# A change to a kernel

A Trainium2 kernel in Tile. Each change is traced through the code before it is run; then its result is given, and at the end why.

## The inputs

From the reference program:

~~~python
D_MODEL = 1024
BATCH = 1
SEQ = 128
DEPTH = 2
DEC_BATCH = 1
DEC_SEQ = 1024
PAST_LEN = 128
GRID_W = 64
HEAD_DIM = 64
CONV_CH = D_MODEL // 4
CONV_K = 31
ATTN_W = (D_MODEL - CONV_CH) // 2
GQA_HEADS = ATTN_W // HEAD_DIM
GQA_KV_HEADS = GQA_HEADS // 3
GQA_GROUP = GQA_HEADS // GQA_KV_HEADS
NA_HEADS = ATTN_W // HEAD_DIM
D_FF = 4 * D_MODEL
NA_WIN_R = 8
NA_WIN_C = 16
NA_CB = 16
NA_KC = NA_CB + NA_WIN_C
Q_BLOCK = 128
ROPE_THETA = 10000.0
EPS = 1e-6
NEG_INF = -1e30
kernel_name = 'hybrid_conv_gqa_natten_prefix_dit'
_drawn_inputs = setup_inputs
def setup_inputs(seed: int = 0) -> dict:
    key = jax.random.key(seed)
    ks = jax.random.split(key, 32)
    f32 = jnp.float32
    nrm = lambda k, shape, s: jax.random.normal(k, shape, f32) * s
    D = D_MODEL
    in_w = 2 * CONV_CH + (GQA_HEADS + 2 * GQA_KV_HEADS) * HEAD_DIM + 3 * NA_HEADS * HEAD_DIM
    return {
        'x_prompt': nrm(ks[0], (BATCH, SEQ, D), 1.0),
        'x_sample': nrm(ks[1], (DEC_BATCH, DEC_SEQ, D), 1.0),
        'cache_attn_k': nrm(ks[2], (DEC_BATCH, DEPTH, PAST_LEN, GQA_KV_HEADS, HEAD_DIM), 1.0),
        'cache_attn_v': nrm(ks[3], (DEC_BATCH, DEPTH, PAST_LEN, GQA_KV_HEADS, HEAD_DIM), 1.0),
        'cache_na_k': nrm(ks[4], (DEC_BATCH, DEPTH, PAST_LEN, NA_HEADS, HEAD_DIM), 1.0),
        'cache_na_v': nrm(ks[5], (DEC_BATCH, DEPTH, PAST_LEN, NA_HEADS, HEAD_DIM), 1.0),
        'c': nrm(ks[6], (DEC_BATCH, D), 1.0),
        'c_ctx': nrm(ks[7], (D,), 1.0),
        'ada_w': nrm(ks[8], (DEPTH, D, 6 * D), 0.5 * D ** -0.5),
        'ada_b': nrm(ks[9], (DEPTH, 6 * D), 0.02),
        'norm1_g': 1.0 + nrm(ks[10], (DEPTH, D), 0.05),
        'norm2_g': 1.0 + nrm(ks[11], (DEPTH, D), 0.05),
        'w_in': nrm(ks[12], (DEPTH, D, in_w), D ** -0.5),
        'conv_dw_w': nrm(ks[13], (DEPTH, CONV_K, CONV_CH), CONV_K ** -0.5),
        'conv_dw_b': nrm(ks[14], (DEPTH, CONV_CH), 0.02),
        'conv_ln_g': 1.0 + nrm(ks[15], (DEPTH, CONV_CH), 0.05),
        'conv_ln_b': nrm(ks[16], (DEPTH, CONV_CH), 0.02),
        'attn_q_g': 1.0 + nrm(ks[17], (DEPTH, HEAD_DIM), 0.05),
        'attn_k_g': 1.0 + nrm(ks[18], (DEPTH, HEAD_DIM), 0.05),
        'na_q_g': 1.0 + nrm(ks[19], (DEPTH, HEAD_DIM), 0.05),
        'na_k_g': 1.0 + nrm(ks[20], (DEPTH, HEAD_DIM), 0.05),
        'na_rpb': nrm(ks[21], (DEPTH, NA_HEADS, 2 * NA_WIN_R - 1, 2 * NA_WIN_C - 1), 0.5),
        'w_out': nrm(ks[22], (DEPTH, D, D), D ** -0.5),
        'mlp_w1': nrm(ks[23], (DEPTH, D, D_FF), D ** -0.5),
        'mlp_w2': nrm(ks[24], (DEPTH, D_FF, D), D_FF ** -0.5),
    }
def setup_inputs(seed=0):
    import zlib
    import numpy as np
    out = dict(_drawn_inputs(seed))
    spreads = {}
    factors = {'cache_attn_k': 8.0,
     'cache_attn_v': 8.0,
     'cache_na_k': 4.127,
     'cache_na_v': 3.272,
     'conv_dw_b': 8.0,
     'conv_ln_g': 7.632,
     'conv_ln_b': 8.0,
     'attn_q_g': 8.0,
     'na_q_g': 8.0,
     'na_rpb': 45.872}
    for name, (base, spread) in spreads.items():
        noise = np.random.default_rng([zlib.crc32(name.encode()), seed]).standard_normal(out[name].shape)
        drawn = base * np.exp(spread * noise) if base else spread * noise
        out[name] = __import__('jax').numpy.asarray(drawn.astype(out[name].dtype))
    for name, factor in factors.items():
        out[name] = (out[name] * factor).astype(out[name].dtype)
    return out
~~~

## The kernel

This version passes the check below. Parts that the changes do not touch are left out, as marked.

~~~python
from contextlib import ExitStack
from functools import partial
from itertools import chain
import numpy as np
import concourse.bass as bass
import concourse.tile as tile
from concourse import mybir
from concourse._compat import with_exitstack
from concourse.masks import make_identity
F32 = mybir.dt.float32
F32R = mybir.dt.float32r
ACTF = mybir.ActivationFunctionType
ALU = mybir.AluOpType
AX = mybir.AxisListType
D = 1024
NS = 1024
NP = 128
NT = NS + NP
KT = D // 128
DEPTH = 2
CONV_K = 31
DH = 64
EPS = 1e-6
NEG = -1e30
# ... lines 25 to 31 stand in the diff
CW = NS + 15 + NP
STEPS = {"A5": 1, "VN": 3}
NORM_WAYS = "vmpvmpvm"
def f32(ap):
    return ap.bitcast(F32)
@with_exitstack
def hybrid_step(ctx, tc, I, O, depth=DEPTH):
    nc = tc.nc
    pers = ctx.enter_context(tc.tile_pool(name="pers", bufs=1))
    dram = ctx.enter_context(tc.tile_pool(name="dram", bufs=1, space=bass.MemoryType.DRAM))
# ... lines 42 to 46 left out
        return f"{p}{count[0]}"
    def S(shape, dt=F32, n="s"):
        return pers.tile([128] + list(shape), dt, tag="S", bufs=N_S, name=nm(n))
    def T(shape, dt=F32, n="t"):
        return pers.tile([128] + list(shape), dt, tag="T", bufs=N_T, name=nm(n))
    def U(shape, dt=F32, n="u"):
        return pers.tile([128] + list(shape), dt, tag="U", bufs=N_U, name=nm(n))
# ... lines 54 to 65 stand in the diff
        if si < 2:
            return tuple(c_block(x, kt)[:, si, o:o + n] for x in range(2)) + ((lambda a: a),)
        return tuple(c_block(x, kt)[:, :, 512:HT] for x in range(2)) + ((lambda a: a.rearrange("p (r c) -> p r c", r=2)),)
    def P(n="ps"):
        return psum.tile([128, 512], F32, tag="p", bufs=8, name=nm(n))
    mm = nc.tensor.matmul
    def act(out, in_, func, scale=1.0, bias=0.0, **k):
        nc.scalar.activation(out=out, in_=in_, func=func, scale=scale, bias=bias, **k)
    def acopy(out, in_):
        nc.scalar.copy(out, in_)
    def tt(out, a, b, op, eng=None):
        (eng or nc.vector).tensor_tensor(out=out, in0=a, in1=b, op=op)
    def stt(out, a, s, b, op0, op1):
        nc.vector.scalar_tensor_tensor(out=out, in0=a, scalar=s, in1=b, op0=op0, op1=op1)
    def ts(out, a, s1, op0, s2=None, op1=None):
        k = {} if op1 is None else {"op1": op1}
        nc.vector.tensor_scalar(out=out, in0=a, scalar1=s1, scalar2=s2, op0=op0, **k)
# ... lines 83 to 86 left out
    HA, HF = (nc.alloc_sbuf_tensor_at(n, [128, 16 * NT], dt, offset=ARENA)[:, :] for n, dt in (("HA", F32R), ("HF", F32)))
    silc = pers.tile([128, KT, 2], F32, name="silc")
    vecs, gains, mod, A1, A2 = {}, {}, {}, {}, {}
    for l in range(depth):
        vecs[l] = pers.tile([128, 132], F32, name=f"vecs{l}")
        mod[l] = pers.tile([128, 2, 48], F32, name=f"mod{l}")
        A1[l] = pers.tile([128, 2, KT], F32, name=f"A1_{l}")
# ... lines 94 to 99 stand in the diff
        return vecs[l][:, 0:48]
    def n1g(l):
        return vecs[l][:, 48:56]
    def n2g(l):
        return vecs[l][:, 56:64]
    def dww(l, j, k):
# ... lines 106 to 108 left out
    def load(out, in_, eng=None):
        (eng or nc.sync).dma_start(out=out, in_=in_)
    stores = []
    def store(out, in_):
        stores.append([3, out, in_])
    def flush(every=False):
        for x in stores:
            x[0] -= 1
        while stores and (every or stores[0][0] <= 0):
            _, out, in_ = stores.pop(0)
            load(out, in_)
    def split(raw, hi, lo, eng=None):
        acopy(hi, raw)
        tt(lo, raw, f32(hi), ALU.subtract, eng)
    def rsq_start(q, y, m):
        act(y, q, ACTF.Ln, scale=1.0 / m, bias=eps)
        act(y, y, ACTF.Exp, scale=-0.5)
    def rsq_end(q, y, t, m):
        stt(t, y, -0.5 / m, y, ALU.mult, ALU.mult)
        stt(t, q, EPS * m, t, ALU.add, ALU.mult)
        stt(y, t, 1.5, y, ALU.add, ALU.mult)
    def sigmoid_of(dst, src):
        ts(dst, src, -1.0, ALU.mult, 44.0, ALU.min)
        sigmoid_end(dst)
    def sigmoid_end(dst):
        act(dst, dst, ACTF.Exp)
        act(dst, dst, ACTF.Ln, bias=ones[:, 0:1])
        act(dst, dst, ACTF.Exp, scale=-1.0)
    def modulation(l, groups, first=False):
        todo = [(r, k) for r in groups for k in range(KT)]
        ready = []
        def fetch():
            if todo:
                r, k = todo.pop(0)
                cols = slice(r * 2048, (r + 1) * 2048)
                if first:
                    if k % 2 == 0:
                        o = {0: 0, 2: 12288, 4: 4096, 6: 8192}[k]
                        aw = HF[:, o:o + 4096].rearrange("p (a b) -> p a b", a=2)
# ... lines 148 to 156 left out
        for _ in range(6 if first else 1):
# ... lines 158 to 195 left out
    def modulation_beside(l, rs):
        todo = [(r, k, b) for r in rs for k in range(KT) for b in range(2)]
        ready = []
        def fetch():
            if todo:
                r, k, b = todo.pop(0)
                aw = T([512], n="aw")
                c = r * 1024 + b * 512
                load(aw, I["ada_w"][l, k * 128:(k + 1) * 128, c:c + 512])
                ready.append(aw)
# ... lines 206 to 208 left out
        for r in rs:
            acc = [T([2, 256], n="macc") for _ in range(4)]
            for k in range(KT):
                for b in range(2):
                    aw = ready.pop(0)
                    for j in range(2):
                        x = aw[:, j * 256:(j + 1) * 256]
                        for s in range(2):
                            a = acc[2 * b + j][:, s, :]
                            if k == 0:
                                ts(a, x, silc[:, k, s:s + 1], ALU.mult)
                            else:
                                stt(a, x, silc[:, k, s:s + 1], a, ALU.mult, ALU.add)
# ... lines 222 to 225 left out
            for _ in range(3):
                yield
            for j in range(4):
                mm(ps[32 * j:32 * j + 1, :], ones[:, 0:1], acc[j].rearrange("p s c -> p (s c)"), start=True, stop=True)
            mt = T([512], n="mt")
# ... lines 231 to 236 left out
            for s in range(2):
                tt(mod[l][:, s, r * 8:(r + 1) * 8].rearrange("p (j b) -> p j b", j=4), ptv[:, s, :, :, 0],
                   ada_b(l)[:, r * 8:(r + 1) * 8].rearrange("p (j b) -> p j b", j=4), ALU.add)
                if r in (1, 4):
                    a, g = ((A1, n1g), (A2, n2g))[r == 4]
                    stt(a[l][:, s, :], mod[l][:, s, r * 8:(r + 1) * 8], 1.0, g(l), ALU.add, ALU.mult)
            yield
    def xs(k, si):
        return X[k][:, si, 0:512] if si < 2 else X[k][:, :, 512:HT] if si == 2 else X[k][:, si - 3, 512:HT]
# ... lines 246 to 254 stand in the diff
            if len(self.acc) < 2:
                a = room([self.n], n="nacc")
                act(like(self.si, a), x, ACTF.Square)
                self.acc.append(a)
# ... lines 259 to 265 stand in the diff
            ps = P("psn")
            mm(ps[:, 0:self.n], ones, self.acc[0], start=True, stop=True)
            room = T if self.n > 128 else U
            y = room([self.n], n="rstd")
            rsq_start(ps[:, 0:self.n], y, D)
            yield
            rsq_end(ps[:, 0:self.n], y, room([self.n], n="nt"), D)
            self.rstd_all = y
            self.acc = None
    def norm_out(parts, hi, lo):
        late = None
        for k in range(KT):
            way, jobs, c = NORM_WAYS[k], [], 0
            for si, rb, A, B in parts:
                n = SEGS[si][1]
                t = (T if n > 128 else U)([n], n="nx")
                jobs.append((t, hi[:, k, c:c + n], lo[:, k, c:c + n], xs(k, si), rb, A[:, k:k + 1], B[:, k:k + 1], partial(like, si)))
                c += n
            for t, _, _, x, rb, a, _, see in jobs:
                if way == "p":
                    tt(see(t), x, see(rb), ALU.mult, nc.gpsimd)
                else:
                    stt(see(t), x, a, see(rb), ALU.mult, ALU.mult)
            if late is not None:
                late()
            for t, h, _, _, _, a, b, _ in jobs:
                act(h if way == "v" else t, t, ACTF.Identity, scale=a if way == "p" else 1.0, bias=b)
                if way != "v":
                    acopy(h, t)
            def late(way=way, jobs=jobs):
                for t, h, l, _, _, _, b, _ in jobs:
                    if way == "v":
                        stt(l, t, b, f32(h), ALU.add, ALU.subtract)
                    else:
                        tt(l, t, f32(h), ALU.subtract, nc.gpsimd)
            if k == KT - 1:
                late()
            if k % 2:
                yield
    def run(g):
        for _ in g:
            pass
    def together(*gs):
        for _ in zip(*gs):
            yield
        for g in gs:
            run(g)
    def x_in(si, xt, nrm):
# ... lines 314 to 322 left out
    def prologue(pr):
# ... lines 324 to 344 left out
        norms = [Norm(si) for si in range(3)]
# ... lines 346 to 356 left out
        for _ in range(4):
            next(m0)
        gs = [nrm.rstd() for nrm in norms]
        for _ in range(2):
# ... lines 361 to 363 left out
        for _ in range(2):
            next(m0)
        pr.prep(nc.gpsimd)
        for _ in range(2):
# ... lines 368 to 390 left out
    def head_stats(x, nt):
        n = nt * (x.shape[2] // 64)
        sq = T([nt, x.shape[2]], n="sq")
# ... lines 394 to 408 left out
        L = Layer()
        L.l, L.unit, L.step, L.prepared, L.tabs = l, -1, -1, False, None
        L.dd = {c: dram.tile([128, 9, n * 128], F32, name=f"dd{c}_{l}")
                for c, n in (("A0", 4), ("A1", 4), ("A2", 2), ("A3", 4), ("A4", 4), ("A5", 2))}
        L.dv = {c: dram.tile([128, 9, n * 64], F32, name=f"dv{c}_{l}") for c, n in (("A2", 2), ("A5", 2), ("VN", 4))}
# ... lines 414 to 441 left out
    def post_rope(L, c, t, nt, xn, o):
        parts = [(0, 4, 0)] if c == "A0" else [(0, 2, 0), (128, 2, 1)]
# ... lines 444 to 459 left out
    def post(L, c, t, nt, ps):
        x = ps[:, 0:nt * 256].rearrange("p (t c) -> p t c", t=nt)
        o = T([nt, 256], n="o")
        lo, hi = slice(0, 128), slice(128, 256)
# ... lines 464 to 498 left out
    def tok_group(L, t, nt, w):
        ps = P("pst")
        for u in range(nt):
            o = ps[:, u * 256:(u + 1) * 256]
            for k in range(KT):
                hi, lo = stat(L, t + u, k)
# ... lines 505 to 510 left out
        ps = P("psf")
# ... lines 512 to 519 left out
    def conv_tap(L, j, k):
        cin, acc = L.cin[j], L.acc[j]
# ... lines 522 to 546 left out
    class Projection:
        def __init__(self, L):
            self.L = L
            self.seq = [(c, i) for c in ORDER for i in range(2)]
            self.raws = []
            self.w = {c: [] for c in ORDER}
        def fetch(self):
            if self.seq:
                c, i = self.seq.pop(0)
                raw = S([4, 256], n="wr")
# ... lines 557 to 562 left out
        def prep(self, eng=None):
            if self.raws:
                c, raw = self.raws.pop(0)
                hi, lo = S([4, 256], F32R, n="wh"), S([4, 256], F32R, n="wl")
# ... lines 567 to 571 left out
        def weights(self, c):
# ... lines 573 to 579 left out
        while si not in L.ready:
            next(pre, None)
    def conv_in(L, pr, pre, fill):
        L.cin, L.acc, w = [None, None], [None, None], [None, None]
# ... lines 584 to 592 left out
        for si in range(2):
# ... lines 594 to 621 left out
        L.tabs = next(L.tabs)
# ... lines 623 to 635 left out
    def project(L, pr, pre, fill):
# ... lines 637 to 639 left out
        for c in ORDER[2:]:
            for g, (t, nt) in enumerate(GROUPS):
# ... lines 642 to 644 left out
                two = post(L, c, t, nt, ps)
# ... lines 646 to 662 left out
        L.h = None
        flush(True)
    def conv_all(L):
        yield from conv_taps(L)
        l = L.l
        L.cin = None
        for si, o, n in OFFS:
# ... lines 670 to 675 left out
            for j in range(2):
                a = L.acc[j][:, o:o + n]
                stt(a, ps[:, 0:n], -1.0 / 256.0, a, ALU.mult, ALU.add)
                sq = T([n], n="lsq")
# ... lines 680 to 708 left out
        for si, o, n in OFFS:
# ... lines 710 to 716 left out
        L.acc = None
# ... lines 718 to 720 left out
        ps = P("pstr")
# ... lines 722 to 728 left out
    def kv_load(L, kind, p, ck, cv):
# ... lines 730 to 741 left out
        src = L.dv["A2"] if kind == "ka" else L.dv["A5"] if p == 0 else L.dv["VN"][:, :, (p - 1) * 128:p * 128]
# ... lines 743 to 779 left out
        ps = trans4([t[:, i] for i in range(n)])
# ... lines 781 to 795 left out
    class Direct:
        def __init__(self, L, kt, si, o, kb):
            self.L, self.kt, self.si, self.o, self.kb = L, kt, si, o, kb
# ... lines 799 to 813 left out
        def scores_na(self, qs, t, bias):
# ... lines 815 to 828 left out
            for j in range(2):
# ... lines 830 to 840 left out
                parts = [(p[:, 0:na], pa[:, 0:na], bf[:, d0 * 64:d0 * 64 + na]),
# ... lines 842 to 865 left out
        def transposes(self):
# ... lines 867 to 874 left out
            for g, jobs in enumerate(groups):
# ... lines 876 to 880 left out
                for x, (j, i) in enumerate(jobs):
                    o, n, _ = self.blocks[i]
# ... lines 883 to 911 left out
    def gqa(L):
# ... lines 913 to 981 left out
        def end(u, acc, R):
# ... lines 983 to 996 left out
            chi, clo, _ = c_put(si, 2 + p, 0, 512)
# ... lines 998 to 1007 left out
        ending, late = iter(()), None
        for u, (p, si) in enumerate(units):
# ... lines 1010 to 1012 left out
            acc = P("psacc")
            R = S([2, 512], n="R")
# ... lines 1015 to 1026 left out
            for kt in range(9):
# ... lines 1028 to 1039 left out
                late = partial(pv, kt, acc, pt, kbs, R, pts)
# ... lines 1041 to 1048 left out
        L.pend = ending
# ... lines 1050 to 1105 left out
        L.prepared = True
        yield
        steps = []
        for u, (p, si) in enumerate(units):
# ... lines 1110 to 1139 left out
    def attention(L, proj, fill, op, out):
# ... lines 1141 to 1151 left out
        for i, _ in enumerate(g):
            if i % 2:
                next(tail, None)
            next(fill, None)
            if L.unit == 5 and (not L.prepared or i in (6 * 18 - 5, 6 * 18 - 2)):
                next(n)
        run(tail)
        k = 0
        for _ in n:
            next(L.pend, None)
            next(fill, None)
            if L.step == 24:
                op.begin()
            if L.step > 25:
                for _ in range(2):
                    next(out)
        run(L.pend)
    class OutProj:
        def __init__(self, L):
            self.L = L
            self.raws, self.w = {}, {}
            self.next = 0
        def fetch(self):
            n, l = self.next, self.L.l
            if n < KT:
                X[n] = S([2, HT], n="X")
                load(X[n].rearrange("p t c -> p (t c)"), dx[l][:, n, :])
                r = S([KT, 128], n="wor")
                load(r, I["w_out"][l, :, n * 128:(n + 1) * 128].rearrange("(k p) n -> p k n", p=128))
                self.raws[n] = r
                self.next += 1
        def prep(self, n):
            if n in self.raws:
                self.w[n] = S([KT, 128], F32R, n="woh"), S([KT, 128], F32R, n="wol")
                split(self.raws.pop(n), *self.w[n])
# ... lines 1187 to 1190 left out
    def update(ps, x, g, n):
        stt(x[:, 0:HH], ps[0][:, 0:HH], g[:, 0, n:n + 1], x[:, 0:HH], ALU.mult, ALU.add)
        stt(x[:, HH:512], ps[1][:, 0:512 - HH], g[:, 0, n:n + 1], x[:, HH:512], ALU.mult, ALU.add)
        stt(x[:, 512:HT], ps[1][:, 512 - HH:HH], g[:, 1, n:n + 1], x[:, 512:HT], ALU.mult, ALU.add)
    def three(ps, wh, wl, bh, bl, start, stop):
        for z, (x, y) in enumerate(((wh, bh), (wh, bl), (wl, bh))):
            for h in range(2):
                mm(ps[h][:, 0:HH], x, y[:, h * HH:(h + 1) * HH], start=(start and z == 0), stop=(stop and z == 2), skip_group_check=True)
# ... lines 1199 to 1205 stand in the diff
                n, t = late.pop(0)
                load(dy[l][:, n, t * HT:(t + 1) * HT], X[n][:, t, :])
        def part(n, t):
            ps = [P("pso"), P("pso")]
            for k in range(KT):
                three(ps, w[n][0][:, k, :], w[n][1][:, k, :], c_block(0, k)[:, t, :], c_block(1, k)[:, t, :], k == 0, k == KT - 1)
                yield "begun"
            update(ps, X[n][:, t, :], g1, n)
            norms[t].add(n)
            norms[3 + t].add(n)
            keep()
            late.append((n, t))
            if t:
                w.pop(n)
        for n in range(KT):
            op.prep(n)
            if n == 0:
                yield from part(n, 0)
            op.prep(n + 1)
            if n:
                run(part(n, 0))
            op.fetch()
            if n < 4:
                run(part(n, 1))
        keep()
        g0 = norm2(L, 0, norms)
# ... lines 1232 to 1238 stand in the diff
        run(begin)
        run(g0)
        yield "rest"
        yield from norm2(L, 1, norms)
    OPS = ["B11", "B21", "B22", "T1", "T2", "T3", "T4"]
    ENDS = ("P2", "P4", "P3")
    PRODUCTS = {"P1": ("A11", "B11"), "P2": ("A12", "B21"), "P3": ("S4", "B22"), "P4": ("A22", "T4"),
                "P5": ("S1", "T1"), "P6": ("S2", "T2"), "P7": ("S3", "T3")}
    def ha(o, i, at=HA):
        return at[:, o + i * HT:o + (i + 1) * HT]
    def block(L, b, i):
        x = {"T1": (i, 0), "T3": (i, 1), "T4": (4 + i, 0), "B22": (4 + i, 1)}.get(b)
        lo = L.low[x[0]][:, x[1], :] if x else ha({"B11": 2304, "B21": 6912, "T2": 11520}[b], i)
        if b in ("T3", "T4"):
            return L.hi34[b][i // 2][:, i % 2, :], lo
        return ha({"B11": 0, "B21": 4608, "T2": 9216, "B22": 13824, "T1": 16128}[b], i), lo
    def norm2(L, t, norms):
        l = L.l
        gs = [norms[si].rstd() for si in (t, 3 + t)]
        for _ in range(3):
            for g in gs:
                next(g, None)
            yield
        def modulated(k):
            for s, si in enumerate((t, 3 + t)):
                x = xs(k, si)
                stt(x, x, A2[l][:, s, k:k + 1], norms[si].rstd_all, ALU.mult, ALU.mult)
# ... lines 1266 to 1302 stand in the diff
            self.raw, self.op = {}, {}
        def load1(self, g, names):
            for a in names:
                m, k = int(a[1]) - 1, int(a[2]) - 1
                r = T([4, 128], n="w1r")
                f = 2 * g + m
                load(r, I["mlp_w1"][self.l, k * 512:(k + 1) * 512, f * 128:(f + 1) * 128].rearrange("(k p) n -> p k n", p=128))
                self.raw[g, a] = r
        def sums1(self, g):
# ... lines 1312 to 1321 stand in the diff
            hi = T([4, 128], F32R, n="w1h")
            acopy(hi, r)
            lo = T([4, 128], F32R, n="w1l")
            tt(lo, r, f32(hi), ALU.subtract)
            self.op[g, a] = hi, lo
        def begin(self):
            self.load1(0, ("A11", "A12"))
            yield
            self.load1(1, ("A11", "A12"))
            self.split1(0, "A11")
            self.split1(0, "A12")
            yield
            self.split1(1, "A11")
            self.split1(1, "A12")
    def mlp(L, M, pre, fill, last):
        l = L.l
        g2 = mod[l][:, :, 40:48]
# ... lines 1339 to 1350 stand in the diff
            hi, lo = M.op.pop((g, a))
            for i in range(4):
                bh, bl = block(L, b, i)
                three(ps, hi[:, i, :], lo[:, i, :], bh, bl, begins and i == 0, i == 3 and p in ENDS)
            taken(g, p, ps)
# ... lines 1356 to 1414 stand in the diff
            g, p = seq[x]
            a = PRODUCTS[p][0]
            if (g, a) in M.op:
# ... lines 1418 to 1447 stand in the diff
                    continue
                steps += [(q, p, gi, (0, 1, 2, 3)) for gi in range(8)]
        early = len(steps)
# ... lines 1451 to 1470 stand in the diff
                    load(e, hd[l][OPS.index(PRODUCTS[p][1]), 8 * q + gi:8 * q + gi + 2].rearrange("g p c -> p g c"))
                    inputs[x], inputs[x + 1] = e[:, 0, :], e[:, 1, :]
        def ready2(x):
            if x >= len(steps) or x in weights:
                return
            q, p, gi, ns = steps[x]
            e = inputs.pop(x)
# ... lines 1478 to 1536 stand in the diff
            fetch(x + 4)
            if x < 8:
                X[x] = S([2, HT], n="X")
                load(X[x].rearrange("p t c -> p (t c)"), dy[l][:, x, :])
# ... lines 1541 to 1547 stand in the diff
            for j, n in enumerate(ns):
# ... lines 1549 to 1565 stand in the diff
        o, n = SEGS[si]
        def tokens(x, i):
            if si < 2:
                return x[:, i * 128:(i + 1) * 128]
            u = U([128], n="yu")
            nc.gpsimd.tensor_copy(like(2, u), x)
            return u
        for hh in halves:
            for i in range(n // 128):
                ps = P("psy")
                for k in range(4):
                    nc.tensor.transpose(ps[:, k * 128:(k + 1) * 128], tokens(xs(hh * 4 + k, si), i), ident)
                y = T([512], n="yo")
                (nc.scalar.copy if i % 2 else nc.vector.tensor_copy)(y, ps)
                dst = O["y_prompt"] if si == 2 else O["y_sample"][o + i * 128:o + (i + 1) * 128]
                load(dst[:, hh * 512:(hh + 1) * 512], y)
                yield
    def norm1(L, si, nrm, known=False):
        l = L.l
        if not known:
            yield from nrm.rstd()
        rb = nrm.rstd_all
        L.h = h_views()
        s = 0 if si < 2 else 1
        yield from norm_out([(si, rb, A1[l][:, s], mod[l][:, s, 0:8])], *L.h[si])
        L.ready.add(si)
    def spill(l, t):
        for k in range(KT):
            load(dx[l][:, k, t * HT:(t + 1) * HT], X[k][:, t, :])
    def send(g, x):
        try:
            g.send(x)
        except StopIteration:
            pass
    def begin_layer(l):
        L = make_layer(l)
        L.h, L.ready = {}, set()
        return L
    with tc.manual_schedule():
        L = begin_layer(0)
        pr = Projection(L)
        pre = prologue(pr)
        next(pre)
        fill = modulation(0, [1, 2])
        for l in range(depth):
            last = l == depth - 1
            op, M = OutProj(L), Mlp(l)
            out = out_proj(L, op, M)
            attention(L, project(L, pr, pre, fill), fill, op, out)
            run(fill)
            while next(out) == "begun":
                pass
# ... lines 1618 to 1627 stand in the diff
                nrm = Norm(0)
                for k in range(KT):
                    nrm.add(k)
                    if k % 2:
                        yield
                rstd = nrm.rstd()
# ... lines 1634 to 1642 left out
                run(rstd)
                yield
                for _ in norm1(N, 0, nrm, True):
                    yield
                    yield
                spill(N.l, 0)
                for _ in range(2):
# ... lines 1650 to 1658 stand in the diff
                for r in rstds:
                    next(r)
                yield
                spill(N.l, 1)
                for r in rstds:
                    next(r)
                yield
                for r in rstds:
                    run(r)
                yield from together(norm1(N, 2, norms[1], True), norm1(N, 1, norms[0], True))
            send(m, start())
            pre = rest_next()
            fill = modulation(l + 1, [1, 2])
            L = N
def _layout(x):
# ... lines 1674 to 1678 left out
    cc = np.stack([x["c"].reshape(KT, 128).T, x["c_ctx"].reshape(KT, 128).T], axis=2)
# ... lines 1680 to 1689 left out
    for a, p in enumerate((t // 64, t % 64)):
# ... lines 1691 to 1748 left out
~~~

## The check

Each version is built for the chip and then run in the instruction-level simulator with its race detector on. The run must end, and the outputs must be finite and agree with the reference within bounds. A version can fail by a data race, a semaphore race, a deadlock, NaN or inf, wrong values, a read of memory that it has not written, or a refusal by the build. The simulator fills memory that was never written with NaN and refuses most reads of bytes that still belong to an earlier tile. Tile gives a tile its slot at its first write; tiles of one tag take their slots in the order in which the code first writes them, while other ready work may be reordered; a deadlock over slots is found when the kernel is built.

## Change 1, to the kernel above

~~~diff
--- before.py
+++ after.py
@@ -25,7 +25,7 @@
 SEGS = [(0, 512), (512, 512), (1024, 128), (1024, 64), (1088, 64)]
 HT, HH = 576, 288
 ARENA = 229344 - 64 * NT
-EARLY = 3
+EARLY = 8
 POOL_TAPS = 22
 GPOOL = 6
 SCAN = 12
@@ -54,12 +54,8 @@
     def V(shape, n="v"):
         return pers.tile([128] + list(shape), F32, tag="V", bufs=24, name=nm(n))
     def h_views():
-        out, o = {}, 0
-        for si in range(3):
-            n = SEGS[si][1]
-            out[si] = tuple(HA[:, o + x * KT * n:o + (x + 1) * KT * n].rearrange("p (k c) -> p k c", k=KT) for x in range(2))
-            o += 2 * KT * n
-        return out
+        return {si: tuple(HA[:, o:o + KT * SEGS[si][1]].rearrange("p (k c) -> p k c", k=KT) for o in two)
+                for si, two in enumerate(((4096, 8192), (0, 12288), (16384, 17408)))}
     def c_block(x, kt):
         return HA.rearrange("p (r x k c) -> p x k r c", r=2, x=2, k=KT)[:, x, kt]
     def c_put(si, kt, o, n):
@@ -94,6 +90,7 @@
         A2[l] = pers.tile([128, 2, KT], F32, name=f"A2_{l}")
     dx = [dram.tile([128, KT, NT], F32, name=f"dx{l}") for l in range(depth)]
     dy = [dram.tile([128, KT, NT], F32, name=f"dy{l}") for l in range(depth)]
+    sd = [dram.tile([EARLY, 128, 2 * HT], F32, name=f"sd{l}") for l in range(depth)]
     hd = [dram.tile([7, 16, 128, HT], F32, name=f"hd{l}") for l in range(depth)]
     X = {}
     def ada_b(l):
@@ -246,9 +243,9 @@
     def like(si, a):
         return a.rearrange("p (r c) -> p r c", r=2) if si == 2 else a
     class Norm:
-        def __init__(self, si):
+        def __init__(self, si, engines=(nc.gpsimd, nc.vector)):
             self.si, self.n = si, SEGS[si][1]
-            self.acc = []
+            self.acc, self.engines = [], engines
         def add(self, k):
             x = xs(k, self.si)
             room = T if self.n > 128 else U
@@ -259,7 +256,7 @@
             else:
                 sq = room([self.n], n="nsq")
                 act(like(self.si, sq), x, ACTF.Square)
-                tt(self.acc[k % 2], self.acc[k % 2], sq, ALU.add, nc.vector if k % 2 else nc.gpsimd)
+                tt(self.acc[k % 2], self.acc[k % 2], sq, ALU.add, self.engines[k % 2])
         def rstd(self):
             tt(self.acc[0], self.acc[0], self.acc[1], ALU.add)
             yield
@@ -1199,7 +1196,7 @@
     def out_proj(L, op, M):
         l = L.l
         g1 = mod[l][:, :, 16:24]
-        norms = {si: Norm(si) for si in (0, 3, 1, 4)}
+        norms = {si: Norm(si, (nc.vector, nc.vector)) for si in (0, 3, 1, 4)}
         w, late = op.w, []
         def keep():
             while late:
@@ -1232,7 +1229,7 @@
         begin = M.begin()
         for n in range(4, KT):
             for k, _ in enumerate(part(n, 1)):
-                if k in (3, 7):
+                if k in (1, 4, 6):
                     next(g0, None)
             next(begin, None)
         keep()
@@ -1266,37 +1263,44 @@
             for s, si in enumerate((t, 3 + t)):
                 x = xs(k, si)
                 act(x, x, ACTF.Identity, bias=mod[l][:, s, 24 + k:25 + k])
-        def parts(b, i, src, eng=None):
+        late = []
+        def parts(b, i, src):
             hi, lo = block(L, b, i)
             acopy(hi, src)
-            tt(lo, src, f32(hi), ALU.subtract, eng)
+            if late:
+                late.pop()()
+            late.append(partial(tt, lo, src, f32(hi), ALU.subtract))
         if t == 0:
             for i in range(4):
                 for b, k in (("B11", i), ("B21", 4 + i)):
                     modulated(k)
-                    parts(b, i, X[k][:, 0, :], nc.gpsimd if k > 3 else None)
-                yield
+                    parts(b, i, X[k][:, 0, :])
+                    yield
+            late.pop()()
             return
         L.hi34 = {b: [S([2, HT], F32R, n="hi34") for _ in range(2)] for b in ("T3", "T4")}
+        modulated(0)
+        modulated(4)
         for i in range(4):
-            modulated(i)
-            modulated(4 + i)
+            if i < 3:
+                modulated(i + 1)
+                modulated(5 + i)
+                yield
             x1, x2, y1, y2 = X[i][:, 0, :], X[i][:, 1, :], X[4 + i][:, 0, :], X[4 + i][:, 1, :]
-            hi, lo = block(L, "T2", i)
             raw = ha(11520, i, HF)
             tt(x1, x2, x1, ALU.subtract)
             tt(raw, y2, x1, ALU.subtract)
-            acopy(hi, raw)
-            tt(x2, y2, x2, ALU.subtract, nc.gpsimd)
-            tt(y1, y1, raw, ALU.subtract, nc.gpsimd)
-            tt(lo, raw, f32(hi), ALU.subtract)
+            parts("T2", i, raw)
+            tt(x2, y2, x2, ALU.subtract)
+            tt(y1, y1, raw, ALU.subtract)
             yield
         L.low = {}
         for k in range(KT):
             L.low[k] = S([2, HT], F32R, n="low")
             for u, b in enumerate(("T1", "T3") if k < 4 else ("T4", "B22")):
-                parts(b, k % 4, X[k][:, u, :], nc.gpsimd if u else None)
-            yield
+                parts(b, k % 4, X[k][:, u, :])
+            yield
+        late.pop()()
     class Mlp:
         def __init__(self, l):
             self.l = l
@@ -1312,10 +1316,10 @@
             r = {a: self.raw[g, a] for a in ("A11", "A12", "A21", "A22")}
             for s in ("S1", "S2", "S4"):
                 self.raw[g, s] = r[s] = T([4, 128], n="w1" + s)
-            tt(r["S1"], r["A21"], r["A22"], ALU.add, nc.gpsimd)
-            tt(r["S2"], r["S1"], r["A11"], ALU.subtract, nc.gpsimd)
+            tt(r["S1"], r["A21"], r["A22"], ALU.add)
+            tt(r["S2"], r["S1"], r["A11"], ALU.subtract)
             tt(r["A21"], r["A11"], r["A21"], ALU.subtract)
-            tt(r["S4"], r["A12"], r["S2"], ALU.subtract, nc.gpsimd)
+            tt(r["S4"], r["A12"], r["S2"], ALU.subtract)
             self.raw[g, "S3"] = self.raw.pop((g, "A21"))
         def split1(self, g, a):
             r = self.raw.pop((g, a))
@@ -1339,12 +1343,22 @@
         banks, ev, stores = {}, {}, []
         def keep(n=0):
             while len(stores) > n:
-                b, g, x = stores.pop(0)
-                load(hd[l][OPS.index(b), g], x)
+                load(*stores.pop(0))
+        region = {"A12": 0, "A11": 4096, "A22": 8192, "A21": 12288}
+        def w2(b, gi):
+            return HF[:, region[b] + gi * 512:region[b] + (gi + 1) * 512]
+        def load2(b, q, gi):
+            m, k = int(b[1]) - 1, int(b[2]) - 1
+            f = 2 * (8 * q + gi) + k
+            load(w2(b, gi), I["mlp_w2"][l, f * 128:(f + 1) * 128, m * 512:(m + 1) * 512])
+        def chain_of(g, p):
+            if p in ("P5", "P3"):
+                return "c"
+            return ("a" if p in ("P1", "P2") else "b") if g < EARLY else "d" if p == "P2" else "a"
         def product(g, p):
             a, b = PRODUCTS[p]
-            chain = {"P1": "a", "P2": "a", "P5": "c", "P3": "c"}.get(p, "b")
-            begins = p in ("P1", "P6", "P5")
+            chain = chain_of(g, p)
+            begins = (g, chain) not in banks
             if begins:
                 banks[g, chain] = [P("ps" + chain), P("ps" + chain)]
             ps = banks[g, chain]
@@ -1356,59 +1370,82 @@
             if p in ENDS:
                 del banks[g, chain]
         def squared(x):
-            stt(x, x, 0.0, x, ALU.max, ALU.mult)
+            act(x, x, ACTF.Relu)
+            act(x, x, ACTF.Square)
         def taken(g, p, ps):
+            early = g < EARLY
             if p == "P1":
                 ev[g] = [S([2, HT], n="ev")]
             if p == "P6":
                 ev[g].append(S([2, HT], n="ev"))
-            s1, h11 = ev[g][0][:, 0, :], ev[g][0][:, 1, :]
-            u2 = u3 = None
-            if len(ev[g]) > 1:
-                u2, u3 = ev[g][1][:, 0, :], ev[g][1][:, 1, :]
+            e1 = ev[g][0]
+            e2 = ev[g][1] if len(ev[g]) > 1 else e1
+            s1, h11 = e1[:, 0, :], e1[:, 1 if early else 0, :]
+            u2, u3 = (e2[:, 0, :], e2[:, 1, :]) if early else (e1[:, 1, :], e2[:, 0, :])
+            h21 = s1 if early else e2[:, 1, :]
             for h in range(2):
                 c = slice(h * HH, (h + 1) * HH)
                 x = ps[h][:, 0:HH]
-                if p == "P1":
-                    acopy(s1[:, c], x)
-                elif p == "P2":
-                    act(h11[:, c], x, ACTF.Relu)
-                    tt(h11[:, c], x, h11[:, c], ALU.mult)
+                to = {"P1": s1, "P2": h11, "P6": u2, "P5": u3, "P7": u3, "P3": u2, "P4": h21}[p][:, c]
+                if p in ("P1", "P5") or p == "P6" and not early:
+                    acopy(to, x)
+                elif p == ("P2" if early else "P4"):
+                    act(to, x, ACTF.Relu)
+                    tt(to, x, to, ALU.mult)
                 else:
-                    o, i = {"P6": (u2, s1), "P7": (u3, s1), "P5": (u3, u3), "P4": (s1, s1), "P3": (u2, u2)}[p]
-                    tt(o[:, c], x, i[:, c], ALU.add)
+                    tt(to, x, (s1[:, c] if p == "P6" else to), ALU.add)
             if p == "P2":
-                stores.append(("B11", g, h11))
-            elif p == "P5":
+                if early:
+                    stores.append((sd[l][g], e1.rearrange("p a c -> p (a c)")))
+                else:
+                    squared(h11)
+                stores.append((hd[l][0, g], h11))
+                if early:
+                    del ev[g]
+            elif p == "P7":
+                if early:
+                    tt(u3, u3, s1, ALU.add)
                 squared(u3)
-                stores.append(("B22", g, u3))
-            elif p == "P4":
-                squared(s1)
-                stores.append(("B21", g, s1))
+                stores.append((hd[l][2, g], u3))
             elif p == "P3":
                 squared(u2)
+            elif p == "P4":
+                if early:
+                    squared(h21)
+                stores.append((hd[l][1, g], h21))
                 e3, e4 = S([2, HT], n="ev"), S([2, HT], n="ev")
-                for o, x, y, b in ((e3[:, 0, :], u2, h11, "T1"), (e3[:, 1, :], u3, e3[:, 0, :], "T2"),
-                                   (e4[:, 0, :], u3, u2, "T3"), (e4[:, 1, :], s1, e3[:, 1, :], "T4")):
-                    tt(o, x, y, ALU.subtract, nc.gpsimd)
-                    stores.append((b, g, o))
+                for b, o, x, y in ((3, e3[:, 0, :], u2, h11), (4, e3[:, 1, :], u3, e3[:, 0, :]),
+                                   (5, e4[:, 0, :], u3, u2), (6, e4[:, 1, :], h21, e3[:, 1, :])):
+                    tt(o, x, y, ALU.subtract)
+                    stores.append((hd[l][b, g], o))
                 del ev[g]
+        def again(g):
+            e = S([2, HT], n="ev")
+            load(e.rearrange("p a c -> p (a c)"), sd[l][g])
+            ev[g] = [e]
         NG = 16
         M.load1(2, ("A11", "A12"))
-        seq = [(0, "P1"), (1, "P1"), (0, "P2"), (2, "P1"), (1, "P2"), (2, "P2")]
-        for x in range(len(seq)):
-            if x == 1:
-                M.split1(2, "A11")
-                M.split1(2, "A12")
-            product(*seq[x])
-            for _ in range(2):
+        seq = [(g, p) for g in range(EARLY) for p in ("P1", "P2")]
+        for x, (g, p) in enumerate(seq):
+            if p == "P1":
+                if g + 2 < EARLY:
+                    M.split1(g + 2, "A11")
+                    M.split1(g + 2, "A12")
+                if g + 3 < EARLY:
+                    M.load1(g + 3, ("A11", "A12"))
+                if g == EARLY - 2:
+                    M.load1(0, ("A11", "A21", "A22", "A12"))
+            product(g, p)
+            keep(2)
+            next(pre, None)
+            if x % 4 == 3:
                 next(pre, None)
-            if x == 2:
-                M.load1(0, ("A11", "A21", "A22", "A12"))
-            if x == 4:
+            if x == len(seq) - 2:
                 M.sums1(0)
-        seq = [(g, p) for g in range(EARLY) for p in ("P6", "P7", "P5", "P4", "P3")]
-        seq += [(g, p) for g in range(EARLY, NG) for p in ("P1", "P6", "P2", "P7", "P5", "P4", "P3")]
+        keep()
+        again(0)
+        seq = [(g, p) for g in range(EARLY) for p in ("P6", "P5", "P7", "P3", "P4")]
+        seq += [(g, p) for g in range(EARLY, NG) for p in ("P1", "P2", "P6", "P5", "P7", "P3", "P4")]
         def prepare(x):
             if x >= len(seq):
                 return
@@ -1418,30 +1455,29 @@
                 return
             if (g, "S4") not in M.raw and (g, "S2") not in M.op and p in ("P1", "P6"):
                 M.sums1(g)
+            if p in ("P1", "P6") and g < EARLY:
+                for b in ("A11", "A12"):
+                    M.raw.pop((g, b), None)
             M.split1(g, a)
         prepare(0)
         run(pre)
         for x, (g, p) in enumerate(seq):
             if p == ("P6" if g < EARLY else "P2") and g + 1 < NG:
-                for a in ("A11", "A12"):
-                    if g + 1 < EARLY:
-                        M.raw.pop((g + 1, a), None)
                 M.load1(g + 1, ("A11", "A21", "A22", "A12"))
+            if p == "P7" and g + 1 < EARLY:
+                again(g + 1)
             prepare(x + 1)
             prepare(x + 2)
             product(g, p)
             keep(3)
-            next(fill, None)
+            if x % 2:
+                next(fill, None)
+            if g == NG - 1 and p != "P1":
+                for j in {"P2": (0, 1, 2, 3), "P6": (4, 5), "P5": (6, 7), "P7": (8, 9, 10), "P3": (11, 12, 13), "P4": (14, 15)}[p]:
+                    load2("A12" if j < 8 else "A11", 0, j % 8)
         run(fill)
-        region = {"A11": 0, "A22": 4096, "A21": 8192, "A12": 12288}
-        def w2(b, gi):
-            return HF[:, region[b] + gi * 512:region[b] + (gi + 1) * 512]
-        def load2(b, q, gi):
-            m, k = int(b[1]) - 1, int(b[2]) - 1
-            f = 2 * (8 * q + gi) + k
-            load(w2(b, gi), I["mlp_w2"][l, f * 128:(f + 1) * 128, m * 512:(m + 1) * 512])
         steps = []
-        order = ("P1", "P2", "P6", "P7", "P4", "P5", "P3")
+        order = ("P2", "P1", "P6", "P7", "P4", "P5", "P3")
         for q in range(2):
             for p in order:
                 if (q, p) in ((1, "P5"), (1, "P3")):
@@ -1451,20 +1487,16 @@
         for half in ((0, 1), (2, 3)):
             for p in ("P5", "P3"):
                 steps += [(1, p, gi, half) for gi in range(8)]
-        inputs, weights, E, later = {}, {}, {}, []
+        inputs, weights = {}, {}
         def fetch(x):
             if x < len(steps):
                 q, p, gi, ns = steps[x]
-                if p == "P1" and q == 0:
-                    load2("A11", q, gi)
-                    if gi % 2:
-                        for j in (gi - 1, gi):
-                            load2("A12", q, j)
-                            load2("A21", q, j)
-                            load2("A22", q, j)
+                if q == 0 and p == "P2":
+                    load2("A21", q, gi)
+                    load2("A22", q, gi)
                 if q == 0 and p in ("P4", "P5", "P3"):
                     load2({"P4": "A11", "P5": "A22", "P3": "A21"}[p], 1, gi)
-                if q == 1 and p == "P1":
+                if q == 1 and p == "P2":
                     load2("A12", 1, gi)
                 if gi % 2 == 0:
                     e = S([2, HT], n="ti")
@@ -1478,59 +1510,32 @@
             two = S([2, HT], F32R, n="ts")
             hi, lo = two[:, 0, :], two[:, 1, :]
             acopy(hi, e)
-            tt(lo, e, f32(hi), ALU.subtract)
             c = slice(ns[0] * 128, (ns[-1] + 1) * 128)
             n = len(ns) * 128
-            r = {"P1": "A11", "P2": "A12", "P7": "A11", "P4": "A22", "P5": "A21", "P3": "A12"}.get(p)
-            if r:
-                src = w2(r, gi)[:, c]
+            a11, a12, a21, a22 = (w2(y, gi) for y in ("A11", "A12", "A21", "A22"))
+            if p == "P6":
+                src = T([512], n="w2s")
+                tt(src, a22, a11, ALU.subtract)
             else:
-                src = T([512], n="w2s")
-                tt(src, w2("A22", gi), w2("A11", gi), ALU.subtract, nc.gpsimd)
-                a = w2("A12", gi)
-                tt(a, a, src, ALU.subtract, nc.gpsimd)
+                src = {"P1": a11, "P2": a12, "P7": a11, "P4": a22, "P5": a21, "P3": a12}[p][:, c]
             wh, wl = T([n], F32R, n="w2h"), T([n], F32R, n="w2l")
             acopy(wh, src)
+            tt(lo, e, f32(hi), ALU.subtract)
             tt(wl, src, f32(wh), ALU.subtract)
-            if p == "P2":
-                a, b, d = (w2(y, gi) for y in ("A11", "A21", "A22"))
-                tt(a, a, b, ALU.subtract, nc.gpsimd)
-                tt(b, b, d, ALU.add, nc.gpsimd)
+            if p == "P1":
+                tt(a11, a11, a21, ALU.subtract)
+                tt(a21, a21, a22, ALU.add)
+            elif p == "P6":
+                tt(a12, a12, src, ALU.subtract)
             weights[x] = wh, wl, hi, lo
-        def add_from(x, src, n):
-            def go():
-                for s, c in enumerate((slice(0, 512), slice(512, HT))):
-                    stt(x[:, c], src[:, c], g2[:, s, n:n + 1], x[:, c], ALU.mult, ALU.add)
-            return go
-        def taken2(p, n, ps):
-            if p == "P1":
-                if n % 2 == 0:
-                    E[n // 2] = S([2, HT], n="e1")
-                e = E[n // 2][:, n % 2, :]
-                for h in range(2):
-                    (nc.scalar.copy if n % 2 else nc.vector.tensor_copy)(e[:, h * HH:(h + 1) * HH], ps[h][:, 0:HH])
-                for m, t in ((n, 1), (n + 4, 0), (n + 4, 1)):
-                    later.append(add_from(X[m][:, t, :], e, m))
-                return
-            m, t = {"P2": (n, 0), "P6": (n, 1), "P7": (n + 4, 1), "P4": (n + 4, 0), "P5": (n + 4, 1), "P3": (n, 1)}[p]
-            if n % 2 == 0 or p in ENDS:
-                update(ps, X[m][:, t, :], g2, m)
-            else:
-                if n == 1:
-                    E["x"] = S([2, HT], n="ex")
-                e = E["x"][:, n // 2, :]
-                for h in range(2):
-                    acopy(e[:, h * HH:(h + 1) * HH], ps[h][:, 0:HH])
-                later.append(add_from(X[m][:, t, :], e, m))
+        TO = {"P2": (0, 0), "P1": (0, 0), "P6": (0, 1), "P7": (4, 1), "P4": (4, 0), "P5": (4, 1), "P3": (0, 1)}
         tail = None
         for x in range(4):
             fetch(x)
         chain = None
         for x, (q, p, gi, ns) in enumerate(steps):
+            M.late = x - early
             if x == early:
-                while later:
-                    later.pop(0)()
-                keep()
                 tail = yield
             if x == 0:
                 keep()
@@ -1541,7 +1546,7 @@
             ready2(x)
             ready2(x + 1)
             ready2(x + 2)
-            begins = gi == 0 and p in ("P1", "P6", "P5")
+            begins = gi == 0 and p in ("P2", "P1", "P5")
             if begins:
                 chain = {n: [P("ps2"), P("ps2")] for n in ns}
             wh, wl, hi, lo = weights.pop(x)
@@ -1549,17 +1554,12 @@
                 c = slice(j * 128, (j + 1) * 128)
                 three(chain[n], wh[:, c], wl[:, c], hi, lo, begins, gi == 7 and p in ENDS)
                 if gi == 7:
-                    taken2(p, n, chain[n])
+                    m, t = TO[p]
+                    update(chain[n], X[n + m][:, t, :], g2, n + m)
             if gi == 7 and p in ENDS:
                 chain = None
-            if gi != 7:
-                for _ in range(2):
-                    if later:
-                        later.pop(0)()
             if tail is not None:
                 next(tail, None)
-        while later:
-            later.pop(0)()
         if tail is not None:
             run(tail)
     def put(si, halves=(0, 1)):
@@ -1618,10 +1618,16 @@
             m = mlp(L, M, out, iter(()) if last else modulation_beside(l + 1, (0, 1)), last)
             next(m)
             if last:
-                send(m, put(0))
-                run(put(2))
-                run(put(1))
+                def upper():
+                    while M.late < 25:
+                        yield
+                    yield from put(1, (1,))
+                    yield from put(2, (1,))
+                send(m, chain(put(0), upper()))
+                run(put(1, (0,)))
+                run(put(2, (0,)))
                 break
+            norms = Norm(1, (nc.vector, nc.vector)), Norm(2, (nc.vector, nc.vector))
             N = begin_layer(l + 1)
             pr = Projection(N)
             def start():
@@ -1650,9 +1656,14 @@
                     pr.prep(nc.gpsimd)
                     yield
                 pr.fetch()
+                while M.late < 17:
+                    yield
+                for k in (4, 5, 0, 1):
+                    for nrm in norms:
+                        nrm.add(k)
+                    yield
             def rest_next():
-                norms = Norm(1), Norm(2)
-                for k in (4, 5, 6, 7, 0, 1, 2, 3):
+                for k in (6, 7, 2, 3):
                     for nrm in norms:
                         nrm.add(k)
                 rstds = [nrm.rstd() for nrm in norms]
~~~

### Trace

1. Hunks in order.
 - `EARLY` goes from 3 to 8; `h_views` gives new column ranges of `HA`.
 - `sd` is a new DRAM tile per layer, `[8, 128, 1152]`.
 - `Norm` takes `engines`; `out_proj` passes vector twice; `g0` is stepped at k in (1, 4, 6).
 - `norm2` defers the low half through `late` and reorders `modulated`.
 - `sums1` moves to vector.
 - In `mlp`, `w2`/`load2`/`region` move up with new columns, and `chain_of` picks the PSUM chains.
 - `taken` uses new halves, `again` reloads `sd`, and both phase orders change.
 - In the second product P2 comes before P1, and `E`, `later` and `taken2` go.
 - In the driver, `upper`, `M.late` and an early start of `norms` are added.

2. `h_views`. Segment 0 is 4096..8192 and 8192..12288. Segment 1 is 0..4096 and 12288..16384. Segment 2 is 16384..17408 and 17408..18432. `HA` has 16 * 1152 = 18432 columns, so the six ranges are disjoint and cover it. The prologue's staging (0, 12288, 4096, 8192) covered the old ranges too, and `norm_out` needs the `mod` values made from it first. Some prologue lines are left out.

3. `g0` for t = 0. It yields 3 times, then 8 times. The loop n = 4..7 steps it 3 times each, 12 in all, and `run(g0)` remains. It writes `HA` 0..9216 (B11, B21), while `part(n, 1)` reads `c_block(.)[:, 1]`, which is 9216..18432. The `dy` stores of `X[n][:, 0]` come before it through `keep()`. Disjoint.

4. `norm2` for t = 1. Is a row used before `modulated`? Rows 0 and 4 come first, and trip i does rows i+1 and 5+i for i < 3, so trip 3 finds all eight done. `raw` shares bytes with T2's low half, so could the deferred `lo` destroy `raw` before `tt(y1, y1, raw)`? `parts("T2", i, raw)` only appends it; it runs at the next `parts` call, after y1 is formed. The i = 3 entry runs in T1's first call, and the last `late.pop()()` takes the final one. Each first write of `L.low[k]` (T1 at the T3 call, T4 at the B22 call) falls before that trip's yield.

5. Early products, g = 0..7 with P1, P2. Both are chain "a": P1 begins it, P2 adds and ends it, so the bank holds A11·B11 then C11. `s1` copies P1, and `h11` becomes relu(C11)·C11. Trip g = 0: `begin` has split 0 and 1; group 2 is split and 3 is loaded. Trip g = 5: 7 is split and nothing is loaded. Trip g = 6 loads the four blocks of group 0, and x = 14 runs `sums1(0)`. Every `M.op` key exists when popped. Only B11 and B21 are read, and both are complete after `run(g0)`.

6. `sd`. At P2 the pair goes to `sd[l][g]`, and `keep()` issues everything before `again(0)`. `again(g + 1)` comes at P7 of g, after all stores are issued, and Tile tracks the DRAM tile. No vector write touches `e1` between finishing and store. `e1` of [128, 1152] fits the row.

7. Early groups, second pass: P6, P5, P7, P3, P4 on chains b, c, b, c, b.
 - u2 = P6 + s1, and u3 = P5.
 - P7 gives u3 = P6+P7+P5, then adds s1, which is C22.
 - P3 gives u2 + P5 + P3, which is C12.
 - P4 gives s1 + P6+P7+P4, which is C21, written over s1 after its last use.

 All agree with the Winograd form of `PRODUCTS`.

8. Late groups. `s1` and `h11` share `e1[:, 0]`, which needs a check. P1 is copied there; chain "d" holds P2 alone; `tt(to, x, to)` gives P1+P2, squared in place. Chain "a" goes on as P1+P6, +P7, +P4, while u2 = `e1[:, 1]`, u3 = `e2[:, 0]` and h21 = `e2[:, 1]`, all distinct. P4 takes the relu product straight from the bank. Each vector instruction has one PSUM input, the most the Trainium skill's PSUM page allows. Six of eight banks are open at most, besides those of `fill`.

9. `prepare`. Load for g+1 comes at P6 (early) or P2 (late); its sums come two steps before its first product. For g < 8 the raw A11 and A12 are dropped only after `sums1`. For g = 8, `load1` happens at (7, P6), and A11 and A12 remain for P1 and P2. Keys close.

10. T slots. At late P2 the live tiles are four raws, four operand halves, four loads and two new halves: 14. The old order gave 13 there. Early the operands are 12 plus two raws, with norm tiles beside. `N_T` and the prefetch depth of `fill` stand in lines left out, so the total cannot be formed; this risk stays open.

11. S slots. Early: X 8, which give way one by one to the low tiles, hi34 4, and about three `ev`. The old code held three `ev` there too. Later, low and hi34 plus two `ev`, one reloaded, and e3/e4 is no more than the three old `ev` with their partners. The removed `E` tiles only free room.

12. Preload of w2 in group 15. Does `load2` overwrite an operand still to be read? After P2, P6 and P5 it fills 0..4096, which is inside B11 (0..4608), last used by P1. After P7, P3 and P4 it fills 4096..8192, the end of B11 and part of B21, used last by P2. The emission order is right, and the `HF`/`HA` overlap was already relied on by the old w2 loads.

13. Second product. A21 and A22 are fetched at q = 0 P2, four steps ahead. P1 replaces a11 by A11−A21 and a21 by A21+A22 after `wl` is made. P6 takes a22−a11, which is S2, and a12 becomes A12−S2. P7, P4, P5, P3 then find the right blocks. For q = 1, A11 at P4 gi is fetched after P7 gi was read; A22 follows P4's read, A21 follows P5's, and A12 follows P3's. Example: P4 gi = 0 is fetched at P7 gi = 4.

14. Sums. P2 alone goes to (0, 0), P1 adds to (0, 0), P1+P6 to (0, 1), +P7 to (4, 1), +P4 to (4, 0), P5 to (4, 1), P5+P3 to (0, 1). These are the four blocks of the result. The begin set (P2, P1, P5) matches the ends P2, P4, P3. The three stores pending at phase end are of g = 15; `fetch(0..3)` reads g = 0..3, and `keep()` follows at x = 0.

15. Tail. There are 96 steps before `early`, then P5 at 0..7, P3 at 8..15, P5 at 16..23, P3 at 24..31. `upper` from 25 reads rows 4..7, final after 23. `start` from 17 adds rows 4 and 5 (final after 7) and 0 and 1 (final after 15). `rest_next` adds 6, 7, 2, 3, and `acc[k % 2]` matches the order of the first two. Neither `while` can spin without end, as `M.late` reaches 31 before `run(tail)`. The driver's `chain` is the itertools import; `mlp` and `product` bind their own.

16. Next layer's segment 0 is written at 4096..12288 during the tail, where A11 and A22 lie; the remaining steps read only A21 and A12. Segments 1 and 2 are written in `rest_next`, after `mlp` ends.

17. Weighing. No wrong value, unordered access or missing key was found. The riskiest new access is `load2` into the arena beside the last products, closed by the table `{"P2": (0, 1, 2, 3), ...}`, which fills only B11 and B21 columns. The remaining doubt is the T slot count, a deadlock if it were too small. The forecast is a pass.

Verdict before the run: it passes the check (chance of passing: 77 in 100).

### Result

The version passed the check. It also gave the right result on a Trainium2 chip.

## Why change 1 passed

A near version read memory that it had not written, or went out of bounds:

~~~text
RuntimeError: Attempt to read data for sbuf tensor HF_68 (id: 11) accessed memory that's potentially conflicting with
  - HA_67 (line 87, id: 10)
~~~

From that version to this one:

~~~diff
--- before.py
+++ after.py
@@ -55,10 +55,6 @@
         return pers.tile([128] + list(shape), F32, tag="V", bufs=24, name=nm(n))
     def h_views():
-        out, o = {}, 0
-        for si in range(3):
-            n = SEGS[si][1]
-            out[si] = tuple(HA[:, o + x * KT * n:o + (x + 1) * KT * n].rearrange("p (k c) -> p k c", k=KT) for x in range(2))
-            o += 2 * KT * n
-        return out
+        return {si: tuple(HA[:, o:o + KT * SEGS[si][1]].rearrange("p (k c) -> p k c", k=KT) for o in two)
+                for si, two in enumerate(((4096, 8192), (0, 12288), (16384, 17408)))}
     def c_block(x, kt):
         return HA.rearrange("p (r x k c) -> p x k r c", r=2, x=2, k=KT)[:, x, kt]
@@ -1349,5 +1345,5 @@
             while len(stores) > n:
                 load(*stores.pop(0))
-        region = {"A12": 0, "A11": 4096, "A21": 8192, "A22": 12288}
+        region = {"A12": 0, "A11": 4096, "A22": 8192, "A21": 12288}
         def w2(b, gi):
             return HF[:, region[b] + gi * 512:region[b] + (gi + 1) * 512]
~~~

The easiest place to break is the arena shared by `HA` and `HF`. After `early`, the last 32 steps are (1, P5) and (1, P3), which read only A21 and A12, because `src` is `a21` for P5 and `a12` for P3. In that same tail, `norm1(N, 0, nrm, True)` writes the next layer's segment 0.

Two lines keep them apart. `h_views` puts segment 0 at 4096..8192 and 8192..12288. `region = {"A12": 0, "A11": 4096, "A22": 8192, "A21": 12288}` puts the two dead blocks exactly there. Segment 1 reuses 0..4096 and 12288..16384, but `pre = rest_next()` is made only after `send(m, start())` returns.

In the near version the old `h_views` puts segment 0 at 0..4096 and 4096..8192. Its `region` has A12 at 0, so the high half lands on A12 while P3 still needs it. The message is a read through `HF` of bytes that now belong to `HA`. It names no block; likely it is P3's `acopy(wh, src)` from A12, since A21 at 8192 stays clear.

The rule comes from the code's column ranges and the message: once another tensor on the same bytes (here `HA` for `HF`) has overwritten a tensor's columns, the simulator refuses most reads of them through that tensor until they are written through it again. The older kernel was safe because A11 and A22 held 0..8192.

The trace in hindsight. The forecast was right. Step 16 decided it: segment 0 falls on A11 and A22 while the tail reads only A21 and A12, and segments 1 and 2 wait for the end of `mlp`. Step 17 then named `load2` as the riskiest access, though the near run shows the step 16 placement to be the fragile one.

Step 8 is false: "Six of eight banks are open at most". Chain d opens and ends at P2, and c opens only at P5, so a+d or a+c makes four; early b+c also makes four. Step 2 is false: staging "covered the old ranges too". It spans 0..16384, and segment 2 lay at 16384..18432.

Step 10 left the T slots open, since `N_T` is left out; the pass settles that no deadlock occurs.

To carry over. When two views alias one arena and a change moves either layout, list which blocks are still read while the other view is being written, and check that the new columns cover only dead ones.
